# A change to a kernel

A Trainium2 kernel in Tile. Each change is traced through the code before it is run; then its result is given, and at the end why.

## The inputs

From the reference program:

~~~python
D_MODEL = 1024
BATCH = 1
SEQ = 256
DEPTH = 2
N_A_LAYERS = DEPTH // 2
N_B_LAYERS = DEPTH - N_A_LAYERS
D_FF = 4 * D_MODEL
NORM_EPS = 1e-6
CHUNK = 128
SGU_WIDTH = D_MODEL
SGU_GROUPS = 8
SGU_GROUP_DIM = SGU_WIDTH // SGU_GROUPS
N_HEADS = 16
N_KV_HEADS = 4
HEADS_PER_GROUP = N_HEADS // N_KV_HEADS
HEAD_DIM = D_MODEL // N_HEADS
CMP_BLOCK = 32
CMP_STRIDE = 16
CMP_HIDDEN = 4 * HEAD_DIM
SEL_BLOCK = 64
N_SELECT = 16
WINDOW = 512
Q_BLOCK = 16
N_BRANCH = 3
FORCE_SCORE = 1e4
kernel_name = 'yoco_gmlp_nsa_hybrid'
_drawn_inputs = setup_inputs
def setup_inputs(seed: int = 0) -> dict:
    key = jax.random.key(seed)
    ks = jax.random.split(key, 32)
    f32 = jnp.float32
    D = D_MODEL
    n = lambda k, shape, s: jax.random.normal(k, shape, f32) * s
    HD = N_HEADS * HEAD_DIM
    return {
        'x': n(ks[0], (BATCH, SEQ, D), 1.0),
        'c': n(ks[1], (BATCH, D), 1.0),
        'ada_w': n(ks[2], (DEPTH, D, 6 * D), D ** -0.5),
        'ada_b': n(ks[3], (DEPTH, 6 * D), 0.05),
        'norm_g': 1.0 + n(ks[4], (DEPTH, 4, D), 0.1),
        'a_w_in': n(ks[5], (N_A_LAYERS, D, 2 * SGU_WIDTH), D ** -0.5),
        'a_ln_g': 1.0 + n(ks[6], (N_A_LAYERS, SGU_WIDTH), 0.1),
        'a_ln_b': n(ks[7], (N_A_LAYERS, SGU_WIDTH), 0.05),
        'a_w_s': n(ks[8], (N_A_LAYERS, SGU_GROUPS, CHUNK, CHUNK), CHUNK ** -0.5),
        'a_b_s': 1.0 + n(ks[9], (N_A_LAYERS, SGU_GROUPS, CHUNK), 0.1),
        'a_w_out': n(ks[10], (N_A_LAYERS, SGU_WIDTH, D), SGU_WIDTH ** -0.5),
        'kv_ada_w': n(ks[11], (D, 2 * D), D ** -0.5),
        'kv_ada_b': n(ks[12], (2 * D,), 0.05),
        'kv_norm_g': 1.0 + n(ks[13], (D,), 0.1),
        'kv_w': n(ks[14], (D, 2 * N_BRANCH * N_KV_HEADS * HEAD_DIM), D ** -0.5),
        'cmp_pos': n(ks[15], (2, CMP_BLOCK, HEAD_DIM), 0.5),
        'cmp_w1': n(ks[16], (2, CMP_BLOCK * HEAD_DIM, CMP_HIDDEN), (CMP_BLOCK * HEAD_DIM) ** -0.5),
        'cmp_b1': n(ks[17], (2, CMP_HIDDEN), 0.05),
        'cmp_w2': n(ks[18], (2, CMP_HIDDEN, HEAD_DIM), CMP_HIDDEN ** -0.5),
        'cmp_b2': n(ks[19], (2, HEAD_DIM), 0.05),
        'b_w_in': n(ks[20], (N_B_LAYERS, D, HD + N_BRANCH * N_HEADS), D ** -0.5),
        'b_w_out': n(ks[21], (N_B_LAYERS, HD, D), HD ** -0.5),
        'ff_w_in': n(ks[22], (DEPTH, D, D_FF), D ** -0.5),
        'ff_w_out': n(ks[23], (DEPTH, D_FF, D), D_FF ** -0.5),
    }
def setup_inputs(seed=0):
    import zlib
    import numpy as np
    out = dict(_drawn_inputs(seed))
    spreads = {}
    factors = {'a_ln_b': 3.981, 'cmp_b1': 6.759, 'cmp_b2': 3.673}
    for name, (base, spread) in spreads.items():
        noise = np.random.default_rng([zlib.crc32(name.encode()), seed]).standard_normal(out[name].shape)
        drawn = base * np.exp(spread * noise) if base else spread * noise
        out[name] = __import__('jax').numpy.asarray(drawn.astype(out[name].dtype))
    for name, factor in factors.items():
        out[name] = (out[name] * factor).astype(out[name].dtype)
    return out
~~~

## The kernel

This version passes the check below.

~~~python
from contextlib import ExitStack
import concourse.bass as bass
import concourse.tile as tile
from concourse import mybir
from concourse.masks import make_identity
from concourse._compat import with_exitstack
F32 = mybir.dt.float32
F32R = mybir.dt.float32r
AF = mybir.ActivationFunctionType
ALU = mybir.AluOpType
AX = mybir.AxisListType
PSUM = bass.MemoryType.PSUM
P = 128
D = 1024
KB = D // P
T = 256
FF = 4096
EPS = 1e-6
NEG = -1e30
RING = 7
LAG = 5
ADA_PE = {"sh10", "sc10", "g10", "sh20", "g11", "sh21", "sc21"}
RATES = (1.5, 0.75, 0.9, 0.3)
@with_exitstack
def trunk(ctx: ExitStack, tc: tile.TileContext, x, c, ada_w, ada_b, norm_g, a_w_in, a_ln_g, a_ln_b,
          a_w_s, a_b_s, a_w_out, kv_ada_w, kv_ada_b, kv_norm_g, kv_w, cmp_pos, cmp_w1, cmp_b1,
          cmp_w2, cmp_b2, b_w_in, b_w_out, ff_w_in, ff_w_out, out):
    nc = tc.nc
    cp = ctx.enter_context(tc.tile_pool(name="cp", bufs=1))
    rawp = ctx.enter_context(tc.tile_pool(name="rawp", bufs=6))
    wp = ctx.enter_context(tc.tile_pool(name="wp", bufs=RING))
    hp = ctx.enter_context(tc.tile_pool(name="hp", bufs=2))
    accp = ctx.enter_context(tc.tile_pool(name="accp", bufs=1))
    tp = ctx.enter_context(tc.tile_pool(name="tp", bufs=4))
    rp = ctx.enter_context(tc.tile_pool(name="rp", bufs=3))
    gp = ctx.enter_context(tc.tile_pool(name="gp", bufs=2))
    sp = ctx.enter_context(tc.tile_pool(name="sp", bufs=14))
    psY = ctx.enter_context(tc.tile_pool(name="psY", bufs=4, space=PSUM))
    psA = ctx.enter_context(tc.tile_pool(name="psA", bufs=2, space=PSUM))
    psT = ctx.enter_context(tc.tile_pool(name="psT", bufs=2, space=PSUM))
    def tmp(name, dt=F32, shape=(P, D)):
        return tp.tile(list(shape), dt, tag="tmp", name=name)
    def pt_tile(name, dt=F32):
        return psT.tile([P, 512], dt, tag="t", name=name)
    def y_tile(name):
        return psY.tile([P, 512], F32, tag="y", name=name)
    def half(hf):
        return slice(hf * 512, hf * 512 + 512)
    def blocks(ap):
        return ap.rearrange("p (k q) -> p k q", q=P)
    xs = [cp.tile([P, D], F32, tag=f"x{ck}", name=f"x{ck}") for ck in range(2)]
    rows = tmp("rows", shape=(P, 2, P))
    nc.scalar.dma_start(rows[112:120, 0, :], c.rearrange("b (k p) -> (b k) p", p=P))
    nc.scalar.dma_start(rows[0:64, 0, :], norm_g.rearrange("l j (k p) -> (l j k) p", p=P))
    nc.scalar.dma_start(rows[64:72, 0, :], kv_norm_g.rearrange("(k p) -> k p", p=P))
    nc.scalar.dma_start(rows[72:80, 0, :], a_b_s.rearrange("l g t -> (l g) t"))
    nc.scalar.dma_start(rows[80:112, 0, :], cmp_pos.rearrange("j (o q) d -> (j o) (q d)", q=2))
    nc.scalar.dma_start(rows[0:96, 1, :], ada_b.rearrange("l (k p) -> (l k) p", p=P))
    nc.scalar.dma_start(rows[96:112, 1, :], kv_ada_b.rearrange("(k p) -> k p", p=P))
    ident = cp.tile([P, P], F32, tag="ident", name="ident")
    make_identity(nc, ident)
    identr = cp.tile([P, P], F32R, tag="identr", name="identr")
    nc.vector.tensor_copy(identr, ident)
    ones = cp.tile([P, P], F32, tag="ones", name="ones")
    nc.gpsimd.memset(ones, 1.0)
    mhalf = cp.tile([P, 1], F32, tag="mhalf", name="mhalf")
    nc.gpsimd.memset(mhalf, -0.5)
    sel = cp.tile([P, 2, P], F32, tag="sel", name="sel")
    nc.gpsimd.memset(sel, 0.0)
    for q in range(4):
        nc.gpsimd.memset(sel[32 * q:32 * q + 1, q % 2, :], 1.0)
    maskn = cp.tile([P, 2, P], F32R, tag="maskn", name="maskn")
    mk = tmp("mk", shape=(P, 2, P))
    nc.gpsimd.memset(mk, 0.0)
    nc.gpsimd.affine_select(out=mk, in_=mk, compare_op=ALU.is_ge, fill=NEG, base=0,
                            pattern=[[0, 2], [-1, P]], channel_multiplier=1)
    nc.vector.tensor_copy(maskn, mk)
    cval = cp.tile([P, 2, 16], F32, tag="cval", name="cval")
    cneg = cp.tile([P, 2, 16], F32, tag="cneg", name="cneg")
    nc.gpsimd.memset(cval, 1.0)
    nc.gpsimd.memset(cneg, 0.0)
    for t_, fill in ((cval, 0.0), (cneg, NEG)):
        nc.gpsimd.affine_select(out=t_, in_=t_, compare_op=ALU.is_ge, fill=fill, base=-31,
                                pattern=[[P, 2], [-16, 16]], channel_multiplier=1)
    pt = pt_tile("pt_rows")
    nc.tensor.transpose(pt[:, 0:120], rows[:120, 0, :], ident[:120, :120])
    nc.tensor.transpose(pt[:, 128:240], rows[:112, 1, :], ident[:112, :112])
    cols = cp.tile([P, 120], F32, tag="cols", name="cols")
    nc.vector.tensor_copy(cols, pt[:, 0:120])
    bcols = cp.tile([P, 112], F32, tag="bcols", name="bcols")
    nc.vector.tensor_copy(bcols, pt[:, 128:240])
    def ngcol(i):
        return cols[:, i * 8:(i + 1) * 8]
    bscol = cols[:, 72:80]
    poscol = cols[:, 80:112]
    cact = cp.tile([P, KB], F32, tag="cact", name="cact")
    nc.scalar.activation(cact, cols[:, 112:120], AF.Exp, scale=-1.0)
    nc.vector.tensor_scalar(cact, cact, 1.0, None, ALU.add)
    nc.vector.reciprocal(cact, cact)
    nc.vector.tensor_tensor(cact, cact, cols[:, 112:120], ALU.mult)
    cact32 = cp.tile([P, KB, 32], F32, tag="cact32", name="cact32")
    nc.vector.tensor_copy(cact32, cact[:, :, None].to_broadcast([P, KB, 32]))
    modcol = {}
    modrow = {}
    def ada_vec(key, w_ap, b_ap, bcol, kind, ng, on_pe):
        def raw_tile(kb):
            raw = rawp.tile([P, D], F32, tag="raw", name=f"aw_{key}_{kb}")
            nc.sync.dma_start(raw, w_ap[kb * P:(kb + 1) * P, :])
            return raw
        if on_pe:
            pv = y_tile(f"pv_{key}")
            if kind == "row":
                br = tmp(f"br_{key}")
                nc.sync.dma_start(br[0:1, :], b_ap)
                for hf in range(2):
                    nc.tensor.matmul(pv[32 * hf:32 * hf + 32, :], ones[0:1, 0:32], br[0:1, half(hf)],
                                     start=True, stop=False)
            for kb in range(KB):
                raw = raw_tile(kb)
                for hf in range(2):
                    q = 32 * (2 * (kb % 2) + hf)
                    nc.tensor.matmul(pv[q:q + 32, :], cact32[:, kb, :], raw[:, half(hf)],
                                     start=(kb == 1 or (kb == 0 and kind != "row")), stop=(kb >= KB - 2))
                yield
            rb = rp.tile([P, 512], F32, tag="r", name=f"rb_{key}")
            nc.scalar.activation(rb, pv, AF.Copy)
        else:
            acc = accp.tile([P, D], F32, tag="acc", name=f"acc_{key}")
            if kind == "row":
                nc.gpsimd.memset(acc, 0.0)
                nc.sync.dma_start(acc[0:1, :], b_ap)
            for kb in range(KB):
                raw = raw_tile(kb)
                cs = cact[:, kb:kb + 1]
                if kb == 0 and kind != "row":
                    nc.vector.tensor_scalar(acc, raw, cs, None, ALU.mult)
                else:
                    nc.vector.scalar_tensor_tensor(acc, raw, cs, acc, ALU.mult, ALU.add)
                yield
        if kind == "row":
            def finish():
                ngb = tmp(f"ngb_{key}")
                nc.sync.dma_start(ngb, ng.partition_broadcast(P))
                g = gp.tile([P, D], F32, tag="g", name=f"g_{key}")
                for hf in range(2):
                    pg = pt_tile(f"pg_{key}_{hf}")
                    if on_pe:
                        nc.tensor.matmul(pg, sel[:, hf, :], rb, start=True, stop=True)
                    else:
                        nc.tensor.matmul(pg, ones, acc[:, half(hf)], start=True, stop=True)
                    nc.vector.tensor_tensor(g[:, half(hf)], pg, ngb[:, half(hf)], ALU.mult)
                return g
            modrow[key] = finish()
        else:
            col = cp.tile([P, KB], F32, tag=f"col_{key}", name=f"col_{key}")
            if on_pe:
                pc = pt_tile(f"pc_{key}")
                for j in range(4):
                    nc.tensor.transpose(pc[:, j * P:(j + 1) * P], rb[:, j * P:(j + 1) * P], ident)
                nc.vector.tensor_reduce(col.rearrange("p (h j) -> p h j", h=2),
                                        pc.rearrange("p (j a h r) -> p h j a r", j=4, a=2, h=2)[:, :, :, :, 0],
                                        AX.X, ALU.add)
            else:
                for hf in range(2):
                    pc = pt_tile(f"pc_{key}_{hf}")
                    for j in range(4):
                        kb = hf * 4 + j
                        nc.tensor.transpose(pc[:, j * P:(j + 1) * P], acc[:, kb * P:(kb + 1) * P], ident)
                    nc.vector.tensor_reduce(col[:, hf * 4:hf * 4 + 4], blocks(pc), AX.X, ALU.add)
            nc.vector.tensor_tensor(col, col, bcols[:, bcol:bcol + 8], ALU.add)
            if ng is not None:
                nc.vector.scalar_tensor_tensor(col, col, 1.0, ng, ALU.add, ALU.mult)
            modcol[key] = col
        yield
    def ada_layer(l, idx, name, kind, ng, on_pe):
        return ada_vec(f"{name}{l}", ada_w[l, :, idx * D:(idx + 1) * D], ada_b[l:l + 1, idx * D:(idx + 1) * D],
                       l * 48 + idx * 8, kind, ng, on_pe)
    bg = [
        ada_layer(0, 0, "sh1", "col", None, "sh10" in ADA_PE),
        ada_layer(0, 1, "sc1", "col", ngcol(0), "sc10" in ADA_PE),
        ada_layer(0, 2, "g1", "row", norm_g[0, 1, :], "g10" in ADA_PE),
        ada_layer(0, 3, "sh2", "col", None, "sh20" in ADA_PE),
        ada_layer(0, 4, "sc2", "col", ngcol(2), "sc20" in ADA_PE),
        ada_layer(0, 5, "g2", "row", norm_g[0, 3, :], "g20" in ADA_PE),
        ada_vec("kvsh", kv_ada_w[:, 0:D], None, 96, "col", None, "kvsh" in ADA_PE),
        ada_vec("kvsc", kv_ada_w[:, D:2 * D], None, 104, "col", ngcol(8), "kvsc" in ADA_PE),
        ada_layer(1, 0, "sh1", "col", None, "sh11" in ADA_PE),
        ada_layer(1, 1, "sc1", "col", ngcol(4), "sc11" in ADA_PE),
        ada_layer(1, 2, "g1", "row", norm_g[1, 1, :], "g11" in ADA_PE),
        ada_layer(1, 3, "sh2", "col", None, "sh21" in ADA_PE),
        ada_layer(1, 4, "sc2", "col", ngcol(6), "sc21" in ADA_PE),
        ada_layer(1, 5, "g2", "row", norm_g[1, 3, :], "g21" in ADA_PE),
    ]
    starts = [0] * 5 + [1] * 5 + [2] * 3 + [3]
    phase = [0]
    def bg_step():
        while bg and starts[-len(bg)] <= phase[0]:
            try:
                next(bg[0])
                return
            except StopIteration:
                bg.pop(0)
    def need(*keys):
        while any(k not in modcol and k not in modrow for k in keys):
            bg_step()
    def gate_row(key):
        need(key)
        return modrow[key]
    wcache = {}
    def weight(key, dst_src):
        if key in wcache:
            return wcache.pop(key)
        raw = rawp.tile([P, D], F32, tag="raw", name=f"w_{key}")
        n = dst_src(raw)
        hi = wp.tile([P, D], F32R, tag="hi", name=f"wh_{key}")
        lo = wp.tile([P, D], F32R, tag="lo", name=f"wl_{key}")
        nc.scalar.activation(hi[:, :n], raw[:, :n], AF.Copy)
        nc.vector.tensor_tensor(lo[:, :n], raw[:, :n], hi[:, :n].bitcast(F32), ALU.subtract)
        wcache[key] = (hi, lo)
        return hi, lo
    def w512(key, w_ap, s, n0):
        def load(raw):
            nc.sync.dma_start(raw.rearrange("p (k n) -> p k n", k=2),
                              w_ap[s * 2 * P:(s + 1) * 2 * P, n0:n0 + 512].rearrange("(k p) n -> p k n", p=P))
            return D
        return weight(key, load)
    def w1024(key, w_ap, kb):
        def load(raw):
            nc.sync.dma_start(raw, w_ap[kb * P:(kb + 1) * P, :])
            return D
        return weight(key, load)
    def mm3(ps, hh, hl, wh, wl, start, stop):
        nc.tensor.matmul(ps, hh, wh, start=start, stop=False)
        nc.tensor.matmul(ps, hh, wl, start=False, stop=False)
        nc.tensor.matmul(ps, hl, wh, start=False, stop=stop)
    def split_out(hi, lo, src):
        nc.scalar.activation(hi, src, AF.Copy)
        nc.vector.tensor_tensor(lo, src, hi.bitcast(F32), ALU.subtract)
    def small(name, n=1):
        return sp.tile([P, 16], F32, tag="small", name=name)[:, :n]
    def rms_rstd(srcs, name):
        v = small(f"ms_{name}", 2)
        for hf in range(2):
            junk = rp.tile([P, 512], F32, tag="r", name=f"junk_{name}_{hf}")
            nc.scalar.activation(junk, srcs[hf], AF.Square, scale=1.0 / 32.0, accum_out=v[:, hf:hf + 1])
        rs = small(f"rs_{name}")
        nc.gpsimd.tensor_scalar(rs, v[:, 0:1], v[:, 1:2], EPS, ALU.add, ALU.add)
        nc.gpsimd.tensor_tensor(rs, rs, mhalf, ALU.pow)
        return rs
    def hpair(name):
        return (hp.tile([P, KB, P], F32R, tag="hh", name=f"hh_{name}"),
                hp.tile([P, KB, P], F32R, tag="hl", name=f"hl_{name}"))
    def modulated(name, parts, sh, sc):
        need(sh, sc)
        hh, hl = hpair(name)
        h = tmp(f"h_{name}")
        for hf in range(2):
            for j in range(4):
                kb = hf * 4 + j
                nc.vector.tensor_scalar(h[:, kb * P:(kb + 1) * P], parts[hf][:, j * P:(j + 1) * P],
                                        modcol[sc][:, kb:kb + 1], modcol[sh][:, kb:kb + 1], ALU.mult, ALU.add)
            split_out(hh[:, hf * 4:hf * 4 + 4, :], hl[:, hf * 4:hf * 4 + 4, :], blocks(h[:, half(hf)]))
        return hh, hl
    def normed(ck, name):
        x_ = xs[ck]
        rs = rms_rstd([x_[:, half(0)], x_[:, half(1)]], f"x{name}")
        xh = tmp(f"xh_{name}")
        parts = []
        for hf in range(2):
            nc.vector.tensor_scalar(xh[:, half(hf)], x_[:, half(hf)], rs, None, ALU.mult)
            pt = pt_tile(f"ptx_{name}_{hf}")
            for j in range(4):
                kb = hf * 4 + j
                nc.tensor.transpose(pt[:, j * P:(j + 1) * P], xh[:, kb * P:(kb + 1) * P], ident)
            parts.append(pt)
        return parts
    def residual(ck, y, gkey, name):
        g = gate_row(gkey)
        t = tmp(f"res_{name}")
        for hf in range(2):
            nc.vector.tensor_tensor(t[:, half(hf)], y[hf], g[:, half(hf)], ALU.mult)
        rs = rms_rstd(y, f"y{name}")
        for hf in range(2):
            q = half(hf)
            nc.vector.scalar_tensor_tensor(xs[ck][:, q], t[:, q], rs, xs[ck][:, q], ALU.mult, ALU.add)
    def proj512(ck, name, w_ap, n0, pair):
        hh, hl = pair
        pa = psA.tile([P, 512], F32, tag="a", name=f"pa_{name}_{n0}_{ck}")
        for s in range(4):
            wh, wl = w512(f"{name}_{n0}_{s}", w_ap, s, n0)
            for j in range(2):
                kb = 2 * s + j
                q = slice(j * 512, j * 512 + 512)
                mm3(pa, hh[:, kb, :], hl[:, kb, :], wh[:, q], wl[:, q], kb == 0, kb == KB - 1)
            yield pa
    def acc1024(y, hh, hl, wh, wl, start, stop):
        for hf in range(2):
            q = slice(hf * 512, hf * 512 + 512)
            mm3(y[hf], hh, hl, wh[:, q], wl[:, q], start, stop)
    def transpose_split(src, hh, hl, name):
        pt = pt_tile(f"pts_{name}")
        for j in range(4):
            nc.tensor.transpose(pt[:, j * P:(j + 1) * P], src[:, j * P:(j + 1) * P], ident)
        split_out(hh, hl, pt.rearrange("p (k q) -> p k q", q=P))
    def feed_forward(ck, l):
        nm = f"ff{l}_{ck}"
        pair = modulated(nm, normed(ck, nm), f"sh2{l}", f"sc2{l}")
        y = [y_tile(f"y_{nm}_{hf}") for hf in range(2)]
        parts = {}
        def stage_in(fb):
            pa = None
            for pa in proj512(ck, f"fi{l}", ff_w_in[l], fb * 512, pair):
                yield
            r = rp.tile([P, 512], F32, tag="r", name=f"r_{nm}_{fb}")
            nc.scalar.activation(r, pa, AF.Relu)
            nc.scalar.activation(r, r, AF.Square)
            hh = rp.tile([P, 4, P], F32R, tag="rh", name=f"rh_{nm}_{fb}", bufs=4)
            hl = rp.tile([P, 4, P], F32R, tag="rl", name=f"rl_{nm}_{fb}", bufs=4)
            transpose_split(r, hh, hl, f"{nm}_{fb}")
            parts[fb] = (hh, hl)
        yield from stage_in(0)
        for fb in range(8):
            if fb < 7:
                yield from stage_in(fb + 1)
            hh, hl = parts.pop(fb)
            for j in range(4):
                kb = fb * 4 + j
                wh, wl = w1024(f"fo{l}_{kb}", ff_w_out[l], kb)
                acc1024(y, hh[:, j, :], hl[:, j, :], wh, wl, kb == 0, kb == 31)
                yield
        residual(ck, y, f"g2{l}", nm)
    sgu = {}
    def sgu_setup(pool):
        lng = pool.tile([P, D], F32, tag="lng", name="lng", bufs=1)
        lnb = pool.tile([P, D], F32, tag="lnb", name="lnb", bufs=1)
        ws = tmp("ws", shape=(P, 8, P))
        nc.sync.dma_start(ws, a_w_s[0].rearrange("g t s -> t g s"))
        nc.sync.dma_start(lng, a_ln_g[0, :].partition_broadcast(P))
        nc.sync.dma_start(lnb, a_ln_b[0, :].partition_broadcast(P))
        nc.gpsimd.affine_select(out=ws, in_=ws, compare_op=ALU.is_ge, fill=0.0, base=0,
                                pattern=[[0, 8], [-1, P]], channel_multiplier=1)
        wsT = pool.tile([P, 8, P], F32, tag="wsT", name="wsT", bufs=1)
        for hf in range(2):
            pt = pt_tile(f"ptws_{hf}")
            for j in range(4):
                nc.tensor.transpose(pt[:, j * P:(j + 1) * P], ws[:, hf * 4 + j, :], ident)
            nc.vector.tensor_copy(wsT[:, hf * 4:hf * 4 + 4, :], pt.rearrange("p (k q) -> p k q", q=P))
        sgu.update(lng=lng, lnb=lnb, wsT=wsT)
    def gmlp(ck, pool):
        nm = f"mix0_{ck}"
        pair = modulated(nm, normed(ck, nm), "sh10", "sc10")
        v = pool.tile([P, D], F32, tag="v", name=f"v_{ck}")
        u = pool.tile([P, D], F32, tag="u", name=f"u_{ck}")
        mix = None
        for b in (2, 3, 0, 1):
            pa = None
            for pa in proj512(ck, "ain", a_w_in[0], b * 512, pair):
                if ck == 0 and not sgu:
                    nc.sync.dma_start(xs[1], x[0, P:2 * P, :])
                    sgu_setup(sgu_pool)
                yield
            dst = v if b >= 2 else u
            q = slice((b % 2) * 512, (b % 2) * 512 + 512)
            nc.scalar.activation(dst[:, q], pa, AF.Gelu_apprx_tanh)
            if b == 3:
                st = small(f"st_{ck}", 12)
                for hf in range(2):
                    nc.vector.bn_stats(st[:, hf * 6:hf * 6 + 6], v[:, hf * 512:hf * 512 + 512])
                mv = small(f"mv_{ck}", 2)
                nc.vector.bn_aggr(mv, st)
                rs = small(f"rs_ln_{ck}")
                nc.gpsimd.tensor_scalar(rs, mv[:, 1:2], EPS, None, ALU.add)
                nc.gpsimd.tensor_tensor(rs, rs, mhalf, ALU.pow)
                nc.vector.tensor_scalar(v, v, mv[:, 0:1], rs, ALU.subtract, ALU.mult)
                nc.vector.tensor_tensor(v, v, sgu["lng"], ALU.mult)
                nc.vector.tensor_tensor(v, v, sgu["lnb"], ALU.add)
                mix = [y_tile(f"mix_{ck}_{hf}") for hf in range(2)]
                for g in range(8):
                    nc.tensor.matmul(mix[g // 4][:, (g % 4) * P:(g % 4 + 1) * P], sgu["wsT"][:, g, :],
                                     v[:, g * P:(g + 1) * P], start=True, stop=True)
        for g in range(8):
            q = slice(g * P, (g + 1) * P)
            nc.vector.scalar_tensor_tensor(u[:, q], mix[g // 4][:, (g % 4) * P:(g % 4 + 1) * P], bscol[:, g:g + 1], u[:, q], ALU.add, ALU.mult)
        hh, hl = hpair(f"ao_{ck}")
        for hf in range(2):
            transpose_split(u[:, hf * 512:hf * 512 + 512], hh[:, hf * 4:hf * 4 + 4, :],
                            hl[:, hf * 4:hf * 4 + 4, :], f"ao_{ck}_{hf}")
        sgu[f"h{ck}"] = (hh, hl)
    def gmlp_out(ck):
        hh, hl = sgu[f"h{ck}"]
        y = [y_tile(f"y_mix0_{ck}_{hf}") for hf in range(2)]
        for kb in range(KB):
            wh, wl = w1024(f"aout_{kb}", a_w_out[0], kb)
            acc1024(y, hh[:, kb, :], hl[:, kb, :], wh, wl, kb == 0, kb == KB - 1)
            yield
        residual(ck, y, "g10", f"mix0_{ck}")
    at = {}
    def nsa_setup(pool):
        at["kT"] = pool.tile([P, 4, 2, 2, T], F32R, tag="kT", name="kT", bufs=1)
        at["V"] = pool.tile([P, 2, 2, 256], F32, tag="V", name="V", bufs=1)
        at["kT2"] = pool.tile([P, 2, 4, P], F32, tag="kT2", name="kT2", bufs=1)
        at["kcH"] = pool.tile([P, 4, 16], F32R, tag="kcH", name="kcH", bufs=1)
        at["kcL"] = pool.tile([P, 4, 16], F32R, tag="kcL", name="kcL", bufs=1)
        at["gate"] = [pool.tile([P, 16, 3], F32, tag=f"gate{i}", name=f"gate{i}", bufs=1) for i in range(2)]
    def keys_values(ck, pair, pool):
        kT, V, kT2 = at["kT"], at["V"], at["kT2"]
        tok = slice(ck * P, (ck + 1) * P)
        for blk in (0, 1, 2):
            pa = None
            for pa in proj512(ck, "kv", kv_w, blk * 512, pair):
                yield
            if blk:
                br = blk - 1
                ke = tmp(f"ke_{ck}_{br}", F32R, (P, 2, 4, 2, 64))
                kp = pa[:, 0:256].rearrange("p (g d) -> p g d", d=64)
                for dup in range(2):
                    nc.scalar.activation(ke[:, 0, :, dup, :], kp, AF.Copy)
                for dup in range(2):
                    nc.vector.tensor_tensor(ke[:, 1, :, dup, :], kp, ke[:, 0, :, dup, :].bitcast(F32), ALU.subtract)
                nc.scalar.activation(V[:, ck, br, :], pa[:, 256:512], AF.Copy)
                for hl in range(2):
                    pt = pt_tile(f"ptk_{ck}_{br}_{hl}", F32R)
                    for g in range(4):
                        nc.tensor.transpose(pt[:, g * P:(g + 1) * P],
                                            ke[:, hl, g, :, :].rearrange("p a d -> p (a d)"), identr)
                    nc.scalar.activation(kT[:, :, hl, br, tok], blocks(pt), AF.Copy)
            else:
                kd = tmp(f"kd_{ck}", F32, (P, 8, 2, 64))
                kp = pa.rearrange("p (g d) -> p g d", d=64)
                nc.scalar.activation(kd[:, :, 0, :], kp, AF.Copy)
                nc.vector.tensor_copy(kd[:, :, 1, :], kp)
                for j in range(2):
                    pt = pt_tile(f"ptc_{ck}_{j}")
                    for g in range(4):
                        nc.tensor.transpose(pt[:, g * P:(g + 1) * P],
                                            kd[:, j * 4 + g, :, :].rearrange("p a d -> p (a d)"), ident)
                    pv = pt.rearrange("p (g q two) -> p g q two", g=4, two=2)
                    nc.scalar.activation(kT2[0:64, j, :, ck * 64:ck * 64 + 64], pv[0:64, :, :, 0], AF.Copy)
                    nc.vector.tensor_copy(kT2[64:128, j, :, ck * 64:ck * 64 + 64], pv[64:128, :, :, 1])
                if ck == 1:
                    compress(pool)
    def compress(pool):
        kT2 = at["kT2"]
        w2r = pool.tile([P, 2, 2, 64], F32, tag="w2r", name="w2r", bufs=1)
        nc.scalar.dma_start(w2r, cmp_w2.rearrange("j (k p) d -> p j k d", p=P))
        w2k = pool.tile([P, 2, 2, 64], F32, tag="w2k", name="w2k", bufs=1)
        for dup in range(2):
            nc.gpsimd.tensor_copy(w2k[:, :, dup, :], w2r[:, 0, :, :])
        b1 = rp.tile([1, 2, 256], F32, tag="r", name="b1")
        nc.scalar.dma_start(b1, cmp_b1[None, :, :])
        b2c = pool.tile([P, 1], F32, tag="b2c", name="b2c", bufs=1)
        for dup in range(2):
            nc.scalar.dma_start(b2c[dup * 64:dup * 64 + 64, :], cmp_b2[0, :].rearrange("(d o) -> d o", o=1))
        b2r = pool.tile([P, 64], F32, tag="b2r", name="b2r", bufs=1)
        nc.scalar.dma_start(b2r, cmp_b2[1, :].partition_broadcast(P))
        ph = psA.tile([P, 512], F32, tag="a", name="ph")
        for oh in range(2):
            blk = []
            for j in range(2):
                bt = rp.tile([P, 8, 4, 15], F32, tag="rl", name=f"blk_{j}_{oh}", bufs=4)
                for i in range(8):
                    o = oh * 8 + i
                    nc.vector.tensor_scalar(bt[:, i, :, :], kT2[:, j, :, o:o + 113:8],
                                            poscol[:, j * 16 + o:j * 16 + o + 1], None, ALU.add)
                blk.append(bt)
            for q in range(2):
                for j in range(2):
                    raw = rawp.tile([P, 4, 256], F32, tag="raw", name=f"w1_{j}_{oh}_{q}")
                    k0 = (oh * 2 + q) * 512
                    nc.sync.dma_start(raw, cmp_w1[j, k0:k0 + 512, :].rearrange("(o p) n -> p o n", p=P))
                    for i in range(4):
                        nc.tensor.matmul(ph[64 * j:64 * j + 60, 0:256],
                                         blk[j][:, q * 4 + i, :, :].rearrange("p g c -> p (g c)"), raw[:, i, :],
                                         start=(oh == 0 and q == 0 and i == 0), stop=False)
        for j in range(2):
            nc.tensor.matmul(ph[64 * j:64 * j + 60, 0:256], ones[0:1, 0:60], b1[:, j, :], start=False, stop=True)
        hid = rp.tile([P, 256], F32, tag="r", name="hid")
        for j in range(2):
            nc.scalar.activation(hid[64 * j:64 * j + 60, :], ph[64 * j:64 * j + 60, 0:256], AF.Gelu_apprx_tanh)
        hk = pool.tile([P, 2, 4, 16], F32, tag="hk", name="hk", bufs=1)
        hv = [rp.tile([P, 4, 4, 32], F32, tag="rl", name=f"hv_{k}", bufs=4) for k in range(2)]
        nc.gpsimd.memset(hk, 0.0)
        for k in range(2):
            nc.gpsimd.memset(hv[k], 0.0)
        for k in range(2):
            for j in range(2):
                pt = pt_tile(f"pth_{k}_{j}")
                s = slice(64 * j, 64 * j + 60)
                nc.tensor.transpose(pt[:, 0:60], hid[s, k * P:(k + 1) * P], ident[s, s])
                src = pt[:, 0:60].rearrange("p (g c) -> p g c", g=4)
                if j == 0:
                    nc.vector.tensor_copy(hk[:, k, :, 0:15], src)
                else:
                    for h in range(4):
                        nc.vector.tensor_copy(hv[k][:, :, h, 0:15], src)
        pk = pt_tile("pk")
        for k in range(2):
            nc.tensor.matmul(pk[:, 0:64], w2k[:, k, :, :].rearrange("p a d -> p (a d)"),
                             hk[:, k, :, :].rearrange("p g c -> p (g c)"), start=(k == 0), stop=(k == 1))
        kc = pool.tile([P, 4, 16], F32, tag="kc", name="kc", bufs=1)
        nc.vector.tensor_scalar(kc, pk[:, 0:64].rearrange("p (g c) -> p g c", g=4), b2c, None, ALU.add)
        split_out(at["kcH"], at["kcL"], kc)
        pv = pt_tile("pv")
        for g in range(4):
            for k in range(2):
                nc.tensor.matmul(pv[:, g * 64:g * 64 + 64], hv[k][:, g, :, :].rearrange("p h c -> p (h c)"),
                                 w2r[:, 1, k, :], start=(k == 0), stop=(k == 1))
        at["vc"] = pool.tile([P, 4, 4, 64], F32, tag="kT2", name="vc", bufs=1)
        nc.gpsimd.memset(at["vc"], 0.0)
        for h in range(4):
            s = slice(32 * h, 32 * h + 32)
            nc.vector.tensor_tensor(at["vc"][s, :, h, :], pv[s, 0:256].rearrange("p (g d) -> p g d", g=4),
                                    b2r[s, None, :].to_broadcast([32, 4, 64]), ALU.add)
        at["cmp"] = True
    def queries(ck, pair, b, pool):
        pa = None
        for pa in proj512(ck, "bin", b_w_in[0], b * 512, pair):
            yield
        qs = tmp(f"qs_{ck}_{b}", F32R, (P, 8, 2, 64))
        qp = pa.rearrange("p (h d) -> p h d", d=64)
        nc.scalar.activation(qs[:, :, 0, :], qp, AF.Copy, scale=0.125)
        nc.vector.scalar_tensor_tensor(qs[:, :, 1, :], qp, 0.125, qs[:, :, 0, :].bitcast(F32), ALU.mult, ALU.subtract)
        for gg in range(2):
            qT = pool.tile([P, 4, P], F32R, tag="qT", name=f"qT_{ck}_{b}_{gg}", bufs=4)
            pt = pt_tile(f"ptq_{ck}_{b}_{gg}", F32R)
            for h in range(4):
                nc.tensor.transpose(pt[:, h * P:(h + 1) * P],
                                    qs[:, gg * 4 + h, :, :].rearrange("p a d -> p (a d)"), identr)
            nc.scalar.activation(qT, blocks(pt), AF.Copy)
            at[f"q{ck}_{b * 2 + gg}"] = qT
    def gates(ck, pair):
        hh, hl = pair
        def load(raw):
            nc.sync.dma_start(raw[:, 0:384].rearrange("p (k n) -> p k n", k=8),
                              b_w_in[0, :, 1024:1072].rearrange("(k p) n -> p k n", p=P))
            return 384
        wh, wl = weight("gate", load)
        pa = psA.tile([P, 512], F32, tag="a", name=f"pg_{ck}")
        for kb in range(KB):
            q = slice(kb * 48, kb * 48 + 48)
            mm3(pa[:, 0:48], hh[:, kb, :], hl[:, kb, :], wh[:, q], wl[:, q], kb == 0, kb == KB - 1)
        gt = at["gate"][ck].rearrange("p h r -> p (h r)")
        nc.scalar.activation(gt, pa[:, 0:48], AF.Exp, scale=-1.0)
        nc.vector.tensor_scalar(gt, gt, 1.0, None, ALU.add)
        nc.vector.reciprocal(gt, gt)
        yield
    def scores(ck, g, pool):
        kT = at["kT"]
        qT = at[f"q{ck}_{g}"]
        nk = (ck + 1) * P
        per = 2 - ck
        pr = [pool.tile([P, 2, nk], F32, tag=f"p{ck}", name=f"p_{ck}_{g}_{h}", bufs=5 - 2 * ck)
              if ck == 0 or h >= 2 else rp.tile([P, 2, nk], F32, tag="rl", name=f"p_{ck}_{g}_{h}", bufs=4)
              for h in range(4)]
        den = small(f"den_{ck}_{g}", 8)
        for h0 in range(0, 4, per):
            sc = psA.tile([P, per, 2, nk], F32, tag="a", name=f"sc_{ck}_{g}_{h0}")
            mx = small(f"mx_{ck}_{g}_{h0}", 2 * per)
            for i in range(per):
                for hl in range(2):
                    nc.tensor.matmul(sc[:, i, :, :], qT[:, h0 + i, :], kT[:, g, hl, :, 0:nk],
                                     start=(hl == 0), stop=False)
                nc.tensor.matmul(sc[:, i, :, ck * P:ck * P + P], identr, maskn, start=False, stop=True)
            nc.vector.tensor_reduce(mx.rearrange("p (i r) -> p i r", r=2), sc, AX.X, ALU.max, negate=True)
            for i in range(per):
                for br in range(2):
                    n = (h0 + i) * 2 + br
                    nc.scalar.activation(pr[h0 + i][:, br, :], sc[:, i, br, :], AF.Exp,
                                         bias=mx[:, 2 * i + br:2 * i + br + 1], accum_out=den[:, n:n + 1])
            for i in range(per):
                yield
        return pr, den
    def weighted(ck, g, pr, den, oT):
        V = at["V"]
        gate = at["gate"][ck]
        cf = small(f"cf_{ck}_{g}", 8)
        nc.vector.reciprocal(cf, den)
        nc.vector.tensor_tensor(cf.rearrange("p (h r) -> p h r", r=2), cf.rearrange("p (h r) -> p h r", r=2),
                                gate[:, 4 * g:4 * g + 4, 1:3], ALU.mult)
        o = oT[64 * (g % 2):64 * (g % 2) + 64, :]
        for br in range(2):
            for h in range(4):
                nc.vector.tensor_scalar(pr[h][:, br, :], pr[h][:, br, :], cf[:, h * 2 + br:h * 2 + br + 1],
                                        None, ALU.mult)
            for kc in range(ck + 1):
                pt = pt_tile(f"ptp_{ck}_{g}_{br}_{kc}")
                for h in range(4):
                    nc.tensor.transpose(pt[:, h * P:(h + 1) * P], pr[h][:, br, kc * P:(kc + 1) * P], ident)
                pT = rp.tile([P, 512], F32, tag="rh", name=f"pT_{ck}_{g}_{br}_{kc}", bufs=4)
                if kc == 1:
                    nc.vector.tensor_copy(pT, pt)
                else:
                    nc.scalar.activation(pT, pt, AF.Copy)
                nc.tensor.matmul(o, V[:, kc, br, g * 64:g * 64 + 64], pT, start=(br == 0 and kc == 0), stop=False)
    def attend_cmp(ck, p2, oT):
        gate = at["gate"][ck][:, 8 * p2:8 * p2 + 8, 0]
        cs = psA.tile([P, 8, 16], F32, tag="a", name=f"cs_{ck}_{p2}")
        for gg in range(2):
            g = 2 * p2 + gg
            qT = at[f"q{ck}_{g}"]
            for h in range(4):
                nc.tensor.matmul(cs[:, gg * 4 + h, :], qT[:, h, :], at["kcH"][:, g, :], start=True, stop=False)
                nc.tensor.matmul(cs[:, gg * 4 + h, :], qT[:, h, :], at["kcL"][:, g, :], start=False, stop=True)
        nm = f"{ck}_{p2}"
        shp = [P, 8, 16]
        sm = rp.tile(shp, F32, tag="r", name=f"sm_{nm}")
        nc.vector.tensor_tensor(sm, cs, cneg[:, None, ck, :].to_broadcast(shp), ALU.add)
        mx = small(f"cmx_{nm}", 8)
        nc.vector.tensor_reduce(mx, sm, AX.X, ALU.max)
        nc.vector.tensor_tensor(sm, sm, mx[:, :, None].to_broadcast(shp), ALU.subtract)
        nc.scalar.activation(sm, sm, AF.Exp)
        nc.vector.tensor_tensor(sm, sm, cval[:, None, ck, :].to_broadcast(shp), ALU.mult)
        den = small(f"cden_{nm}", 8)
        nc.vector.tensor_reduce(den, sm, AX.X, ALU.add)
        nc.vector.tensor_scalar(den, den, 0.5, None, ALU.max)
        nc.vector.reciprocal(den, den)
        nc.vector.tensor_tensor(den, den, gate, ALU.mult)
        pc = rp.tile([P, 8, 32], F32, tag="r", name=f"pc_{nm}")
        nc.gpsimd.memset(pc, 0.0)
        nc.vector.tensor_tensor(pc[:, :, 0:16], sm, den[:, :, None].to_broadcast(shp), ALU.mult)
        pt = pt_tile(f"ptcm_{nm}")
        for gg in range(2):
            nc.tensor.transpose(pt[:, gg * P:(gg + 1) * P],
                                pc[:, 4 * gg:4 * gg + 4, :].rearrange("p h c -> p (h c)"), ident)
        pcT = rp.tile([P, 2, P], F32, tag="rh", name=f"pcT_{nm}", bufs=4)
        nc.scalar.activation(pcT, pt[:, 0:256].rearrange("p (g q) -> p g q", q=P), AF.Copy)
        for gg in range(2):
            for h in range(4):
                nc.tensor.matmul(oT[64 * gg:64 * gg + 64, h * P:(h + 1) * P], at["vc"][:, 2 * p2 + gg, h, :],
                                 pcT[:, gg, :], start=False, stop=(h == 3))
    def nsa(ck, pool):
        nm = f"mix1_{ck}"
        parts = normed(ck, nm)
        xT = tmp(f"xT_{nm}")
        for hf in range(2):
            nc.scalar.activation(xT[:, half(hf)], parts[hf], AF.Copy)
        kvpair = modulated(f"kv_{ck}", parts, "kvsh", "kvsc")
        yield from keys_values(ck, kvpair, pool)
        bpair = modulated(f"b_{ck}", [xT[:, half(0)], xT[:, half(1)]], "sh11", "sc11")
        yield from gates(ck, bpair)
        hh = hl = None
        for p2 in range(2):
            yield from queries(ck, bpair, p2, pool)
            oT = y_tile(f"oT_{ck}_{p2}")
            for gg in range(2):
                pr, den = yield from scores(ck, 2 * p2 + gg, pool)
                weighted(ck, 2 * p2 + gg, pr, den, oT)
            while "cmp" not in at:
                yield "wait"
            attend_cmp(ck, p2, oT)
            if p2 == 0:
                o0 = oT
            else:
                hh, hl = hpair(f"o_{ck}")
                for i, o in enumerate((o0, oT)):
                    split_out(hh[:, 4 * i:4 * i + 4, :], hl[:, 4 * i:4 * i + 4, :], blocks(o))
            yield
        at[f"o{ck}"] = (hh, hl)
    def nsa_out(ck):
        hh, hl = at[f"o{ck}"]
        y = [y_tile(f"y_mix1_{ck}_{hf}") for hf in range(2)]
        for p2 in range(2):
            for h in range(4):
                kb = p2 * 4 + h
                def load(raw):
                    for gp2 in range(2):
                        r0 = ((2 * p2 + gp2) * 4 + h) * 64
                        nc.sync.dma_start(raw[gp2 * 64:gp2 * 64 + 64, :], b_w_out[0, r0:r0 + 64, :])
                    return D
                wh, wl = weight(f"bout_{kb}", load)
                acc1024(y, hh[:, kb, :], hl[:, kb, :], wh, wl, kb == 0, kb == KB - 1)
                yield
        residual(ck, y, "g11", f"mix1_{ck}")
    def drive(stages):
        gens = [stages(0), stages(1)]
        done = [False, False]
        pos = [0, 0]
        waiting = False
        credit = 0.0
        while not all(done):
            if not done[0] and (done[1] or (pos[0] - pos[1] <= LAG and not waiting)):
                ck = 0
            else:
                ck = 1
            try:
                if next(gens[ck]) == "wait":
                    waiting = "cmp" not in at
                    continue
                waiting = waiting and "cmp" not in at
                pos[ck] += 1
            except StopIteration:
                done[ck] = True
            if ck == 0:
                credit += RATES[phase[0]]
                while credit >= 1.0:
                    credit -= 1.0
                    bg_step()
    state = {}
    def chunk(ck):
        if ck == 0:
            phase[0] = 0
        yield from gmlp(ck, sgu_pool)
        if ck == 1:
            sgu_cm.__exit__(None, None, None)
        yield from gmlp_out(ck)
        if ck == 0:
            phase[0] = 1
        yield from feed_forward(ck, 0)
        if ck == 0:
            phase[0] = 2
            state["cm"] = tc.tile_pool(name="nsa", bufs=1)
            state["np"] = state["cm"].__enter__()
            nsa_setup(state["np"])
        yield from nsa(ck, state["np"])
        if ck == 1:
            state["cm"].__exit__(None, None, None)
        yield from nsa_out(ck)
        if ck == 0:
            phase[0] = 3
        yield from feed_forward(ck, 1)
        for hf in range(2):
            nc.sync.dma_start(out[0, ck * P:(ck + 1) * P, half(hf)], xs[ck][:, half(hf)])
        yield
    nc.sync.dma_start(xs[0], x[0, 0:P, :])
    need("sh10", "sc10")
    sgu_cm = tc.tile_pool(name="sgu", bufs=2)
    sgu_pool = sgu_cm.__enter__()
    drive(chunk)
_INS = ['x', 'c', 'ada_w', 'ada_b', 'norm_g', 'a_w_in', 'a_ln_g', 'a_ln_b', 'a_w_s', 'a_b_s', 'a_w_out',
        'kv_ada_w', 'kv_ada_b', 'kv_norm_g', 'kv_w', 'cmp_pos', 'cmp_w1', 'cmp_b1', 'cmp_w2', 'cmp_b2',
        'b_w_in', 'b_w_out', 'ff_w_in', 'ff_w_out']
_OUTS = [((1, 256, 1024), 'float32')]
def kernel(**inputs):
    import numpy as _np
    import concourse.bacc as _bacc
    import concourse.tile as _tile
    from concourse import mybir as _mybir
    from concourse.bass_utils import run_bass_kernel_spmd as _run
    nc = _bacc.Bacc("TRN2", target_bir_lowering=False, num_devices=1)
    arrays, args = {}, []
    for name in _INS:
        a = _np.ascontiguousarray(inputs[name])
        arrays[f"in_{name}_dram"] = a
        args.append(nc.dram_tensor(f"in_{name}_dram", a.shape, _mybir.dt.from_np(a.dtype), kind="ExternalInput").ap())
    for i, (shape, dtype) in enumerate(_OUTS):
        dt = _mybir.dt.from_np(_np.dtype(dtype))
        args.append(nc.dram_tensor(f"out_{i}_dram", shape, dt, kind="ExternalOutput").ap())
    with _tile.TileContext(nc) as tc:
        trunk(tc, *args)
    r = _run(nc, [arrays], core_ids=[0])
    return r.results[0]["out_0_dram"]
~~~

## The check

Each version is built for the chip and then run in the instruction-level simulator with its race detector on. The run must end, and the outputs must be finite and agree with the reference within bounds. A version can fail by a data race, a semaphore race, a deadlock, NaN or inf, wrong values, a read of memory that it has not written, or a refusal by the build. The simulator fills memory that was never written with NaN and refuses most reads of bytes that still belong to an earlier tile. Tile gives a tile its slot at its first write; tiles of one tag take their slots in the order in which the code first writes them, while other ready work may be reordered; a deadlock over slots is found when the kernel is built. The race detector takes semaphore waits and drains, with what follows from them, as order. Queue order serves between TensorE's matmuls and transposes, except in the row-tile case below; on another engine it does not order a compute instruction's write after an earlier compute instruction's read, whatever the distance. It also counts as data races, when nothing orders them, two engines on one PSUM bank and 32-partition quadrant, reads included; two matmuls from different row tiles of one tiling mode into one bank and quadrant; and two Pool instructions in which different Q7 cores both read or both write the same 16 partitions, the cores being counted from each operand's start partition. A wait on an engine's compute instruction covers its earlier compute instructions. Most reads of SBUF or PSUM bytes last written under another tensor's name are refused, padding included.

## Change 1, to the kernel above

~~~diff
--- before.py
+++ after.py
@@ -20,7 +20,7 @@
 RING = 7
 LAG = 5
 ADA_PE = {"sh10", "sc10", "g10", "sh20", "g11", "sh21", "sc21"}
-RATES = (1.5, 0.75, 0.9, 0.3)
+RATES = (1.0, 0.75, 0.9, 0.3)
 @with_exitstack
 def trunk(ctx: ExitStack, tc: tile.TileContext, x, c, ada_w, ada_b, norm_g, a_w_in, a_ln_g, a_ln_b,
           a_w_s, a_b_s, a_w_out, kv_ada_w, kv_ada_b, kv_norm_g, kv_w, cmp_pos, cmp_w1, cmp_b1,
~~~

### Trace

1. There is one hunk. `RATES` goes from `(1.5, 0.75, 0.9, 0.3)` to `(1.0, 0.75, 0.9, 0.3)`. Only the phase-0 rate in `drive` changes. It moves where `bg_step()` emits the `ada_vec` instructions relative to the chunk code. Tags that may be affected: psY "y" (4 slots), psT "t" (2 slots), accp "acc" (1), rawp "raw" (6). No shape or index changes.

2. Cost of one vector. In `ada_vec` the loop over `KB` = 8 yields eight times, then the tail (column or row work) runs up to the last `yield`, so there are nine steps. The next `next(bg[0])` raises StopIteration, `bg.pop(0)` runs, and the loop goes on to the following vector within the same `bg_step`. A pop therefore costs no step.

3. State at the start of `drive`. `need("sh10", "sc10")` took 18 steps; `sc10` sits exhausted but unpopped. Phase 0 has `starts` = 0 for five vectors, leaving g10, sh20 and sc20, which is 27 steps. `g20` has start 1 and is held back.

4. Count of chunk-0 calls in phase 0. `gmlp` yields 4 blocks x 4 = 16 times (calls 1 to 16). Call 17 runs the gmlp tail and the first `gmlp_out` trip; calls 17 to 24 are its eight yields. Call 25 runs `residual`, sets `phase[0] = 1` and enters `feed_forward(0, 0)`. Only `ck == 0` calls add credit.

5. Old rate: after 18 calls the credit is 27, so sc20 is complete well before call 25. New rate: one step per call. Steps 1 to 9 are g10, 10 to 18 are sh20, and 19 to 24 are sc20 with kb 0 to 5. At call 25 three steps of sc20 remain: kb 6, kb 7 and the tail.

6. Can chunk 1 supply the missing steps? With `LAG = 5`, chunk 0 makes call 25 with pos[0] = 24 and pos[1] at least 19, so chunk 1 is in `gmlp_out`. Its calls add no credit, and its earlier needs (sh10, sc10) are already met. It does not advance sc20.

7. g10 at call 25: is the gate row late? `residual` calls `gate_row("g10")`; g10 finished at step 9, so nothing extra is emitted. Its `pv_g10` y tile has its last read in the `rb` copy of that vector, so that tile does not block the "y" tag.

8. Now the call `pair = modulated(nm, normed(ck, nm), f"sh2{l}", f"sc2{l}")`. Arguments are evaluated first, so `normed` emits the transposes into `ptx_ff0_0_0` and `ptx_ff0_0_1`. These are two tiles of tag "t", and psT has `bufs=2`. Both are returned in `parts`, and their only readers are still to come.

9. `modulated` then starts with `need(sh, sc)`. sh20 exists and sc20 does not, so `bg_step` runs three times. "sc20" is not in `ADA_PE`, so the tail takes the else branch: `pc = pt_tile(f"pc_{key}_{hf}")` for hf 0 and 1, each first written by `nc.tensor.transpose(pc[...], acc[...], ident)`. These are further tiles of tag "t", after both ptx tiles in code order.

10. Can `pc_sc20_0` get a slot? One becomes free only when a ptx tile has had its last read. Those reads are `nc.vector.tensor_scalar(h[...], parts[hf][...], modcol[sc][:, kb:kb + 1], modcol[sh]..., ...)`. The scalar operand is `modcol["sc20"]`, written by `tensor_reduce(col[...], blocks(pc), ...)` on that same pc tile, then by the add of `bcols` and the scale.

11. The circle: pc waits for a ptx slot, ptx waits for its reader, the reader waits for col, and col waits for pc. Could the scheduler write pc before ptx? First writes of one tag follow code order, so ptx_0 and ptx_1 take the two slots first. Both halves use col columns of sc20, so neither frees early.

12. Remaining places: the acc tag has one holder at a time, since sh20 is on the PE and sc20 is the first vector with acc. Later phases keep their rates but lie behind the block in step 11.

13. Forecast: the slot cycle on psT tag "t" at chunk 0's first feed-forward is certain on every schedule, and it appears when the kernel is built, before any value is computed. A deadlock is expected.

Verdict before the run: it deadlocks (chance of passing: 3 in 100).

### Result

The version deadlocked.

~~~text
DeadlockException: Deadlock detected!
Tile acc_g20_1061 (needed by I-1062, InstMemset from kernel.py::130) is waiting for a slot of tag 'acc' of pool 'accp' (bufs=1); all of that tag's slots are held by acc_sc20_815.
Tile pc_sc20_0_999 (needed by I-1000, InstMatmult from kernel.py::168) is waiting for a slot of tag 't' of pool 'psT' (bufs=2); all of that tag's slots are held by ptx_ff0_0_0_981, ptx_ff0_0_1_987.
Tile aw_g20_5_1252 (needed by I-1253, InstDMACopy from kernel.py::108) is waiting for a slot of tag 'raw' of pool 'rawp' (bufs=6); all of that tag's slots are held by aw_g20_0_1064, aw_g20_1_1085, aw_g20_2_1106, aw_g20_3_1158, aw_g20_4_1231, w_fi0_512_3_1240.
Tile wh_fi0_512_3_1242 (needed by I-1244, InstActivation from kernel.py::217) is waiting for a slot of tag 'hi' of pool 'wp' (bufs=7); all of that tag's slots are held by wh_fi0_0_0_1033, wh_fi0_0_1_1051, wh_fi0_0_2_1075, wh_fi0_0_3_1096, wh_fi0_512_0_1130, wh_fi0_512_1_1148, wh_fi0_512_2_1221.
If the tiles on a line above must be live at the same time, raise bufs= for their tag or give some of them another tag.
  line 748, in kernel: with _tile.TileContext(nc) as tc:
~~~

## Trying a fix

Step 11 already found this fault. pc_sc20_0_999 waits for a 't' slot of psT (bufs=2), both held by ptx_ff0_0_0_981 and ptx_ff0_0_1_987, whose readers wait for sc20's column. acc_g20_1061 follows from it. A repair can call need before normed; nsa has the same order.

~~~diff
--- before.py
+++ after.py
@@ -305,4 +305,5 @@
     def feed_forward(ck, l):
         nm = f"ff{l}_{ck}"
+        need(f"sh2{l}", f"sc2{l}")
         pair = modulated(nm, normed(ck, nm), f"sh2{l}", f"sc2{l}")
         y = [y_tile(f"y_{nm}_{hf}") for hf in range(2)]
@@ -631,4 +632,5 @@
     def nsa(ck, pool):
         nm = f"mix1_{ck}"
+        need("kvsh", "kvsc")
         parts = normed(ck, nm)
         xT = tmp(f"xT_{nm}")
~~~

The three missing sc20 steps now precede both ptx tiles, so its pc tiles find free slots and acc_sc20 is released. From call 25 the credit is 0.75 with sc20 exhausted, as at the old rate, so 64 feed-forward calls still supply 48 steps for the 45 of phase 1. The risk is the y tag: pv_sh20 now overlaps mix_0 and mix_1, five tiles for four slots, but the message shows no y wait and chunk 0 got past it. Chance of passing: 92 in 100.

The patched version passed the check.

The run confirms that `need` before `normed` removes the build's deadlock at rate 1.0; it was not made on a chip. The patch cures the fault and keeps the change whole: three steps of sc20 are emitted ahead of the ptx transposes. The hunk in `nsa` was not tested alone and by the counts emits nothing at these rates. `gmlp` keeps the old order, covered by `need("sh10", "sc10")` before `drive`.

## Why change 1 failed

The rule comes from the check's text and the code: first writes of one tag follow code order, and a tile's slot is free only after its last read. Where the holders fill every slot of a tag, work that must be done before any of them can have its last read may therefore not need a new slot of that tag. Before the change, three credits per two calls finished sc20 by call 18, so `need` in `modulated` emitted nothing while the ptx tiles were live. The call order was the same; only the count protected it.

On a chip. The build stops while the instructions are being ordered, so no program exists and nothing reaches a chip.

The trace in hindsight. The forecast was right. Steps 8 to 11 decided it, with the counts of steps 3 to 5. The message confirms the pair and settles step 11's question whether pc could be written before ptx. Step 12's single acc holder agrees with the message; the second acc tile's wait follows from the stalled sc20 tail. The trace named no second fault, and the run of the patched version showed none. No step rested on left-out lines.

To carry over. When a change alters how fast background work is emitted, count its steps against every `need`, and check whether the caller already holds all slots of a tag that the late work must write before those slots can be released.
